# A change to a kernel

A Trainium2 kernel in Tile. Each change is traced through the code before it is run; then its result is given, and at the end why.

## The reference

~~~python
import math
import jax, jax.numpy as jnp
from jax import lax
import numpy as np
D_MODEL = 1024
BATCH = 1
SEQ = 256
DEPTH = 2
CHUNK = 64
N_META = 16
SSM_WIDTH = D_MODEL // 2
SSM_GROUP = 16
N_SSM_GROUPS = SSM_WIDTH // SSM_GROUP
SSM_STATE = 64
HEAD_DIM = 64
ATTN_HEADS = (D_MODEL // 2) // HEAD_DIM
ATTN_WIDTH = ATTN_HEADS * HEAD_DIM
Q_BLOCK = 128
D_FF = 2816
N_BRANCH = 2
RMS_EPS = 1e-6
DT_MIN, DT_MAX = 1e-3, 1e-1
IN_WIDTH = SSM_WIDTH + 3 * ATTN_WIDTH + ATTN_HEADS + N_BRANCH * D_MODEL
kernel_name = "hybrid_s5_fox_macaron_meta"
def rmsnorm(x, g):
    xf = x.astype(jnp.float32)
    y = xf * lax.rsqrt(jnp.mean(xf * xf, axis=-1, keepdims=True) + RMS_EPS)
    return (y * g.astype(jnp.float32)).astype(x.dtype)
def swiglu(h, w_gate, w_up, w_down):
    return (jax.nn.silu(h @ w_gate) * (h @ w_up)) @ w_down
def _complex_combine(left, right):
    a1r, a1i, b1r, b1i = left
    a2r, a2i, b2r, b2i = right
    return (a2r * a1r - a2i * a1i,
            a2r * a1i + a2i * a1r,
            a2r * b1r - a2i * b1i + b2r,
            a2r * b1i + a2i * b1r + b2i)
def s5_mixer(u, a_re, a_im, log_dt, b_re, b_im, c_re, c_im, d_skip, w_glu):
    f32 = jnp.float32
    bsz, L, _ = u.shape
    ug = u.astype(f32).reshape(bsz, L, N_SSM_GROUPS, SSM_GROUP)
    dt = jnp.exp(log_dt.astype(f32))[:, None]
    lam_re = a_re.astype(f32)
    lam_im = a_im.astype(f32)
    mag = jnp.exp(lam_re * dt)
    ab_re = mag * jnp.cos(lam_im * dt)
    ab_im = mag * jnp.sin(lam_im * dt)
    den = lam_re * lam_re + lam_im * lam_im
    n_re = ab_re - 1.0
    coef_re = (n_re * lam_re + ab_im * lam_im) / den
    coef_im = (ab_im * lam_re - n_re * lam_im) / den
    bu_re = jnp.einsum('blgc,gpc->blgp', ug, b_re.astype(f32))
    bu_im = jnp.einsum('blgc,gpc->blgp', ug, b_im.astype(f32))
    bb_re = coef_re * bu_re - coef_im * bu_im
    bb_im = coef_re * bu_im + coef_im * bu_re
    a_r = jnp.broadcast_to(ab_re, bb_re.shape)
    a_i = jnp.broadcast_to(ab_im, bb_im.shape)
    _, _, h_re, h_im = lax.associative_scan(_complex_combine, (a_r, a_i, bb_re, bb_im), axis=1)
    y = (jnp.einsum('blgp,gcp->blgc', h_re, c_re.astype(f32))
         - jnp.einsum('blgp,gcp->blgc', h_im, c_im.astype(f32))
         + d_skip.astype(f32).reshape(N_SSM_GROUPS, SSM_GROUP) * ug)
    y = jax.nn.gelu(y.reshape(bsz, L, SSM_WIDTH)).astype(u.dtype)
    z = y @ w_glu
    return z[..., :SSM_WIDTH] * jax.nn.sigmoid(z[..., SSM_WIDTH:])
def forgetting_attention(q, k, v, f_logit):
    L = q.shape[1]
    log_f = jax.nn.log_sigmoid(f_logit.astype(jnp.float32))
    cum = jnp.cumsum(log_f, axis=1).transpose(0, 2, 1)
    scale = HEAD_DIM ** -0.5
    outs = []
    for start in range(0, L, Q_BLOCK):
        end = min(start + Q_BLOCK, L)
        qb = q[:, start:end]
        kb = k[:, :end]
        vb = v[:, :end]
        s = jnp.einsum('bqhd,bkhd->bhqk', qb, kb).astype(jnp.float32) * scale
        s = s + cum[:, :, start:end, None] - cum[:, :, None, :end]
        causal = jnp.arange(end)[None, :] <= jnp.arange(start, end)[:, None]
        s = jnp.where(causal, s, -jnp.inf)
        p = jax.nn.softmax(s, axis=-1)
        outs.append(jnp.einsum('bhqk,bkhd->bqhd', p.astype(v.dtype), vb))
    return jnp.concatenate(outs, axis=1)
def setup_inputs(seed: int = 0) -> dict:
    key = jax.random.key(seed)
    ks = iter(jax.random.split(key, 40))
    f32 = jnp.float32
    def nrm(shape, scale):
        return jax.random.normal(next(ks), shape, f32) * scale
    def gain(shape):
        return 1.0 + nrm(shape, 0.02)
    G, P, C = N_SSM_GROUPS, SSM_STATE, SSM_GROUP
    x = jax.random.normal(next(ks), (BATCH, SEQ, D_MODEL), f32)
    meta = nrm((N_META, D_MODEL), 1.0)
    g_ffn1 = gain((DEPTH, D_MODEL))
    w1_gate = nrm((DEPTH, D_MODEL, D_FF), D_MODEL ** -0.5)
    w1_up = nrm((DEPTH, D_MODEL, D_FF), D_MODEL ** -0.5)
    w1_down = nrm((DEPTH, D_FF, D_MODEL), D_FF ** -0.5)
    g_mix = gain((DEPTH, D_MODEL))
    w_in = nrm((DEPTH, D_MODEL, IN_WIDTH), D_MODEL ** -0.5)
    b_gate = nrm((DEPTH, N_BRANCH * D_MODEL), 0.02)
    b_f = 2.0 + nrm((DEPTH, ATTN_HEADS), 0.5)
    n_idx = jnp.arange(P, dtype=f32)
    ssm_a_re = -0.5 + nrm((DEPTH, G, P), 0.01)
    ssm_a_im = math.pi * n_idx + nrm((DEPTH, G, P), 0.01)
    ssm_log_dt = jax.random.uniform(next(ks), (DEPTH, G), f32,
                                    minval=math.log(DT_MIN), maxval=math.log(DT_MAX))
    ssm_b_re = nrm((DEPTH, G, P, C), (2.0 * C) ** -0.5)
    ssm_b_im = nrm((DEPTH, G, P, C), (2.0 * C) ** -0.5)
    ssm_c_re = nrm((DEPTH, G, C, P), (2.0 * P) ** -0.5 * 4.0)
    ssm_c_im = nrm((DEPTH, G, C, P), (2.0 * P) ** -0.5 * 4.0)
    ssm_d = nrm((DEPTH, SSM_WIDTH), 1.0)
    w_glu = nrm((DEPTH, SSM_WIDTH, 2 * SSM_WIDTH), SSM_WIDTH ** -0.5)
    w_br_a = nrm((DEPTH, SSM_WIDTH, D_MODEL), SSM_WIDTH ** -0.5)
    w_br_b = nrm((DEPTH, ATTN_WIDTH, D_MODEL), ATTN_WIDTH ** -0.5)
    w_o = nrm((DEPTH, D_MODEL, D_MODEL), D_MODEL ** -0.5)
    g_ffn2 = gain((DEPTH, D_MODEL))
    w2_gate = nrm((DEPTH, D_MODEL, D_FF), D_MODEL ** -0.5)
    w2_up = nrm((DEPTH, D_MODEL, D_FF), D_MODEL ** -0.5)
    w2_down = nrm((DEPTH, D_FF, D_MODEL), D_FF ** -0.5)
    g_final = gain((D_MODEL,))
    return {"x": x, "meta": meta,
            "g_ffn1": g_ffn1, "w1_gate": w1_gate, "w1_up": w1_up, "w1_down": w1_down,
            "g_mix": g_mix, "w_in": w_in, "b_gate": b_gate, "b_f": b_f,
            "ssm_a_re": ssm_a_re, "ssm_a_im": ssm_a_im, "ssm_log_dt": ssm_log_dt,
            "ssm_b_re": ssm_b_re, "ssm_b_im": ssm_b_im, "ssm_c_re": ssm_c_re, "ssm_c_im": ssm_c_im,
            "ssm_d": ssm_d, "w_glu": w_glu, "w_br_a": w_br_a, "w_br_b": w_br_b, "w_o": w_o,
            "g_ffn2": g_ffn2, "w2_gate": w2_gate, "w2_up": w2_up, "w2_down": w2_down,
            "g_final": g_final}
def reference(x, meta, g_ffn1, w1_gate, w1_up, w1_down, g_mix, w_in, b_gate, b_f,
              ssm_a_re, ssm_a_im, ssm_log_dt, ssm_b_re, ssm_b_im, ssm_c_re, ssm_c_im,
              ssm_d, w_glu, w_br_a, w_br_b, w_o, g_ffn2, w2_gate, w2_up, w2_down, g_final):
    bsz = x.shape[0]
    h = jnp.concatenate([jnp.broadcast_to(meta[None].astype(x.dtype), (bsz, N_META, D_MODEL)), x], axis=1)
    L = h.shape[1]
    o_u = 0
    o_q = o_u + SSM_WIDTH
    o_k = o_q + ATTN_WIDTH
    o_v = o_k + ATTN_WIDTH
    o_f = o_v + ATTN_WIDTH
    o_g = o_f + ATTN_HEADS
    for l in range(DEPTH):
        h = h + 0.5 * swiglu(rmsnorm(h, g_ffn1[l]), w1_gate[l], w1_up[l], w1_down[l])
        n = rmsnorm(h, g_mix[l])
        z = n @ w_in[l]
        u = z[..., o_u:o_q]
        q = z[..., o_q:o_k].reshape(bsz, L, ATTN_HEADS, HEAD_DIM)
        k = z[..., o_k:o_v].reshape(bsz, L, ATTN_HEADS, HEAD_DIM)
        v = z[..., o_v:o_f].reshape(bsz, L, ATTN_HEADS, HEAD_DIM)
        f_logit = z[..., o_f:o_g] + b_f[l]
        gates = jax.nn.sigmoid(z[..., o_g:] + b_gate[l])
        y_a = s5_mixer(u, ssm_a_re[l], ssm_a_im[l], ssm_log_dt[l], ssm_b_re[l], ssm_b_im[l],
                       ssm_c_re[l], ssm_c_im[l], ssm_d[l], w_glu[l])
        y_b = forgetting_attention(q, k, v, f_logit).reshape(bsz, L, ATTN_WIDTH)
        merged = gates[..., :D_MODEL] * (y_a @ w_br_a[l]) + gates[..., D_MODEL:] * (y_b @ w_br_b[l])
        h = h + merged @ w_o[l]
        h = h + 0.5 * swiglu(rmsnorm(h, g_ffn2[l]), w2_gate[l], w2_up[l], w2_down[l])
    return rmsnorm(h[:, N_META:], g_final)
_drawn_inputs = setup_inputs
def setup_inputs(seed=0):
    import zlib
    import numpy as np
    out = dict(_drawn_inputs(seed))
    spreads = {}
    factors = {'g_ffn1': 4.446,
     'g_mix': 5.09,
     'b_gate': 8.0,
     'ssm_a_re': 8.0,
     'g_ffn2': 5.161,
     'g_final': 2.793}
    for name, (base, spread) in spreads.items():
        noise = np.random.default_rng([zlib.crc32(name.encode()), seed]).standard_normal(out[name].shape)
        drawn = base * np.exp(spread * noise) if base else spread * noise
        out[name] = __import__('jax').numpy.asarray(drawn.astype(out[name].dtype))
    for name, factor in factors.items():
        out[name] = (out[name] * factor).astype(out[name].dtype)
    return out
~~~

## The kernel

This version passes the check below. Parts that the changes do not touch are left out, as marked.

~~~python
import numpy as np
import concourse.bacc as bacc
import concourse.bass as bass
import concourse.tile as tile
from concourse import bass_utils, mybir
F32 = mybir.dt.float32
F32R = mybir.dt.float32r
I32 = mybir.dt.int32
AF = mybir.ActivationFunctionType
ALU = mybir.AluOpType
AX = mybir.AxisListType
PSUM = bass.MemoryType.PSUM
P = 128
D = 1024
KD = D // P
SEQ = 256
NMETA = 16
T = SEQ + NMETA
DFF = 2816
NF = DFF // P
DEPTH = 2
HEADS = 8
HD = 64
NJ = 16
TS = T // 2
EPS = 1e-6
LEAD = 4
RAW = 4
SMALL = 200
FFN_BUDGET = 900.0
QKV_BUDGET = 1600.0
GATE_BUDGET = 3000.0
LATE_BUDGET = 2600.0
EARLY_B = 0
LATE_GATES = 16
MID = 6
WARM = 10
START = 8
BLOCK = 1024
MASKED = -float(2.0 ** 100)
O_U, O_Q, O_K, O_V, O_F, O_G = 0, 512, 1024, 1536, 2048, 2056
MAGIC = 12582912.0
TOKB = ((0, NMETA), (NMETA, P), (NMETA + P, P))
PCOL = {}
def _pcols():
    n = 0
    for name, w in (("g1", KD), ("gm", KD), ("g2", KD), ("bg", 16), ("bf", 1), ("d", 4)):
        for l in range(DEPTH):
            PCOL[name, l] = n
            n += w
    PCOL["gf", 0] = n
    n += KD
    for name in ("are", "aim", "ldt"):
        PCOL[name, 0] = n
        n += DEPTH * NJ
    return n
NPAR = _pcols()
C_L, C_R, C_SEL = 0, 3, 6
R_ID, R_MASK, R_MASK0 = 0, P, 2 * P
NCONST, NCONSTR = 14, 2 * P + NMETA
def layer_units():
    ffn = [KD * P] * (2 * NF) + [8 * P, 8 * P, 6 * P] * KD
    mix = [KD * P] * 4 + [KD * 32] + [KD * P] * 28 + [KD * P] * (4 + 4 + 4 + 8)
    return ffn + mix + ffn
def plan():
    units = layer_units() * DEPTH
    blocks, where, off = [], [], 0
    for i, w in enumerate(units):
        if i > 4 and blocks and blocks[-1][1] + w <= BLOCK:
            blocks[-1][1] += w
        else:
            blocks.append([off, w])
        where.append((len(blocks) - 1, blocks[-1][1] - w, w))
        off += w
    return blocks, where, off
BLOCKS, WHERE, NCOL = plan()
class Slots:
    def __init__(self, pool, tag, n, shape):
        self.pool, self.tag, self.shape = pool, tag, shape
        self.free, self.held, self.count = list(range(n)), {}, 0
    def take(self, dt=F32):
        i = self.free.pop(0)
        self.count += 1
        t = self.pool.tile(self.shape, dt, tag=f"{self.tag}{i}", name=f"{self.tag}{i}_{self.count}", bufs=1)
        self.held[id(t)] = (i, t)
        return t
    def give(self, *tiles):
        for t in tiles:
            self.free.append(self.held.pop(id(t))[0])
class Tiles:
    def __init__(self, slots, n, dt=F32):
        self.slots = slots
        self.t = [slots.take(dt) for _ in range((n + 3) // 4)]
    def __call__(self, i, n=1):
        t = self.t[i // 4]
        return t[:, i % 4] if n == 1 else t[:, i % 4 : i % 4 + n]
    def give(self):
        self.slots.give(*self.t)
class Weights:
    def __init__(self, nc, pool, dram):
        self.nc, self.pool, self.dram = nc, pool, dram
        self.raw, self.part = {}, {}
        self.nb = self.nh = self.nl = self.nu = 0
    def load(self):
        if self.nb >= len(BLOCKS):
            return
        off, w = BLOCKS[self.nb]
        t = self.pool.tile([P, BLOCK], F32, tag="raw", name=f"raw{self.nb}", bufs=RAW)
        src = self.dram[off * P : (off + w) * P].rearrange("(p n) -> p n", p=P)
        self.nc.sync.dma_start(t[:, :w], src)
        self.raw[self.nb] = t
        self.nb += 1
    def high(self, parts=1):
        i, nc = self.nh, self.nc
        if i >= len(WHERE):
            return
        b, c, w = WHERE[i]
        while self.nb <= min(b + RAW - 1, len(BLOCKS) - 1):
            self.load()
        r = self.raw[b][:, c : c + w]
        hi = self.pool.tile([P, D], F32R, tag="wh", name=f"wh{i}", bufs=LEAD + 1)
        for c in range(0, w, w // parts):
            nc.scalar.copy(hi[:, c : c + w // parts], r[:, c : c + w // parts])
        self.part[i] = (hi, r)
        self.nh += 1
    def low(self, parts=1):
        i, nc = self.nl, self.nc
        if i >= len(WHERE):
            return
        w = WHERE[i][2]
        hi, r = self.part[i]
        lo = self.pool.tile([P, D], F32R, tag="wl", name=f"wl{i}", bufs=LEAD)
        for c in range(0, w, w // parts):
            k = slice(c, c + w // parts)
            nc.vector.tensor_sub(lo[:, k], r[:, k], hi[:, k].bitcast(F32))
        self.part[i] = (hi, lo)
        self.nl += 1
    def take(self):
        hi, lo = self.part.pop(self.nu)
        self.nu += 1
        return hi, lo
def body(tc, nc, ins, out):
    v, s, pe = nc.vector, nc.scalar, nc.tensor
    with (
        tc.tile_pool(name="const", bufs=1) as cp,
        tc.tile_pool(name="w", bufs=1) as wp,
        tc.tile_pool(name="m4", bufs=1) as mp,
        tc.tile_pool(name="tmp", bufs=1) as tp,
        tc.tile_pool(name="ps", bufs=1, space=PSUM) as pp,
        tc.tile_pool(name="b2", bufs=1, space=PSUM) as bp,
        tc.manual_schedule(),
    ):
        names = iter(range(10**6))
        halves = Slots(mp, "m", 17, [P, 4, T])
        banks = Slots(pp, "ps", 6, [P, 512])
        temps = Slots(tp, "t", 6, [P, T])
        bank, tmp = banks.take, temps.take
        def big(n, dt=F32):
            return Tiles(halves, n, dt)
        def buf(tag, bufs, shape, dt=F32):
            return tp.tile(shape, dt, tag=tag, name=f"{tag}{next(names)}", bufs=bufs)
        W = Weights(nc, wp, ins["wts"])
        h = cp.tile([P, KD, T], F32, name="h")
        par = cp.tile([P, NPAR], F32, name="par")
        con = cp.tile([P, NCONST], F32, name="con")
        nc.scalar.dma_start(par, ins["par"])
        for d in range(0, KD, 2):
            nc.sync.dma_start(h[:, d : d + 2], ins["hT"][:, d : d + 2])
            if d in (0, 4):
                W.load()
        nc.gpsimd.dma_start(con, ins["con"])
        rcon = cp.tile([P, NCONSTR], F32R, name="rcon")
        identr, ident = rcon[:, R_ID : R_ID + P], rcon[:, R_ID : R_ID + P].bitcast(F32)
        ones = cp.tile([P, P], F32, name="ones")
        v.memset(ones, 1.0)
        eps = cp.tile([P, 1], F32, name="eps")
        v.memset(eps, EPS)
        s.activation(buf("nbf", 2, [P, 1]), eps, AF.Copy, scale=eps)
        acc = cp.tile([P, T], F32, name="acc")
        rstd = cp.tile([P, T], F32, name="rstd")
        def pc(name, l, i=0, n=1):
            c = PCOL[name, l] + i
            return par[:, c : c + n]
        state = {"tick": 0, "bg": None, "credit": 0.0, "budget": FFN_BUDGET}
        queue, tails, mids = [], [], []
        tail = tails.append
        def later(n, fn):
            queue.append((state["tick"] + n, fn))
        def due(limit):
            while True:
                for i, (t, fn) in enumerate(queue):
                    if t <= limit:
                        queue.pop(i)
                        fn()
                        break
                else:
                    return
        def background(all_of_it=False):
            g = state["bg"]
            state["credit"] = min(state["credit"], 0.0) + state["budget"]
            while g is not None and (all_of_it or state["credit"] > 0):
                c = next(g, None)
                if c is None:
                    state["bg"] = g = None
                elif c < 0:
                    return
                else:
                    state["credit"] -= c
        def tick():
            state["tick"] += 1
            pump = not state.pop("pumped", False)
            if pump:
                W.high()
            due(state["tick"])
            if pump:
                W.low()
            background()
            while tails:
                tails.pop(0)()
        def flush():
            due(10**9)
            while tails:
                tails.pop(0)()
        def finish_background():
            while state["bg"] is not None or mids:
                background(True)
                for fn in [mids.pop(0) for _ in range(len(mids))]:
                    fn()
                due(state["tick"] + 1)
        def unit(ps, hi, lo, c0, ks, xh, xl, k0, t0, first=True, last=True, l0=0, width=P):
            n = T - t0
            ks = range(ks) if isinstance(ks, int) else ks
            for i in ks:
                if len(mids) and i == MID:
                    for fn in [mids.pop(0) for _ in range(len(mids))]:
                        fn()
                a, b = (w[:, c0 + i * width : c0 + (i + 1) * width] for w in (hi, lo))
                mh, ml = xh(k0 + i)[:, t0:], xl(l0 + k0 + i)[:, t0:]
                pe.matmul(ps[:width, :n], lhsT=a, rhs=mh, start=first and i == ks[0], stop=False)
                pe.matmul(ps[:width, :n], lhsT=a, rhs=ml, start=False, stop=False)
                pe.matmul(ps[:width, :n], lhsT=b, rhs=mh, start=False, stop=last and i == ks[-1])
        def group(specs, early, kts, xh, xl, t0, l0=0):
            for i, (ps, hi, lo, c0) in enumerate(specs):
                unit(ps, hi, lo, c0, early, xh, xl, 0, t0, True, False, l0)
                if i == 0:
                    W.high()
                    W.low()
                    state["pumped"] = True
            for ps, hi, lo, c0 in specs:
                unit(ps, hi, lo, c0, range(early, kts), xh, xl, 0, t0, False, True, l0)
        def split(hi, lo, x, then=None, when=None):
            s.copy(hi, x)
            def low():
                v.tensor_sub(lo, x, hi.bitcast(F32))
                if then is not None:
                    then()
            if when is None:
                later(1, low)
            else:
                when(low)
        def norm_in(d, gname, l, hh, hl, t0):
            x, g = h[:, d, t0:], pc(gname, l, d)
            a, b = hh(d)[:, t0:], hl(d)[:, t0:]
            s.activation(a, x, AF.Copy, scale=g)
            def low():
                v.scalar_tensor_tensor(b, x, g, a.bitcast(F32), ALU.mult, ALU.subtract)
            later(1, low)
        def square(d, t0):
            q = acc if d == 0 else tmp()
            s.activation(q[:, t0:], h[:, d, t0:], AF.Square)
            def add():
                v.tensor_add(acc[:, t0:], acc[:, t0:], q[:, t0:])
                temps.give(q)
            if d:
                later(1, add)
        def norm_scale(t0):
            ps = bank()
            pe.matmul(ps[:, : T - t0], lhsT=ones, rhs=acc[:, t0:], start=True, stop=True)
            def root():
                r = tmp()
                s.activation(r[:, t0:], ps[:, : T - t0], AF.Sqrt, bias=eps, scale=1.0 / D)
                v.reciprocal(rstd[:, t0:], r[:, t0:])
                temps.give(r)
                banks.give(ps)
            later(1, root)
        def ffn(hh, hl, t0, finish, opening=None, closing=None):
            n = T - t0
            ah, al = big(NF, F32R), big(NF, F32R)
            for f in range(NF):
                pg, pu = bank(), bank()
                if f == 0:
                    early = KD - 1 if opening is None else KD - 2
                    group([(pg, *W.take(), 0), (pu, *W.take(), 0)], early, KD, hh, hl, t0)
                    if opening is None:
                        norm_scale(t0)
                    else:
                        opening()
                    tick()
                else:
                    unit(pg, *W.take(), 0, KD, hh, hl, 0, t0)
                    tick()
# ... lines 302 to 304 left out
                def e1(pg=pg, pu=pu, f=f):
# ... lines 306 to 310 left out
                    def e2():
                        v.tensor_mul(y[:, :n], y[:, :n], pu[:, :n])
                        banks.give(pu)
                        s.copy(ah(f)[:, t0:], y[:, :n])
                        def e3():
                            v.tensor_sub(al(f)[:, t0:], y[:, :n], ah(f)[:, t0:].bitcast(F32))
                            temps.give(y)
                        later(1, e3)
                    later(1, e2)
                later(4 if f == 0 and opening is not None else 1, e1)
                tick()
            hh.give()
# ... lines 323 to 332 left out
                def e(ps=ps, d=d):
                    t = tmp()
                    v.tensor_mul(t[:, t0:], ps[:, :n], rstd[:, t0:])
                    banks.give(ps)
                    v.scalar_tensor_tensor(h[:, d, t0:], t[:, t0:], 0.5, h[:, d, t0:], ALU.mult, ALU.add)
                    temps.give(t)
                    finish(d)
# ... lines 340 to 344 left out
        ssm = {n: cp.tile([P, N2], F32, name=f"ssm_{n}") for n in ("mag", "er", "ei", "kr", "ki")}
        def small(name):
            return tp.tile([P, N2], F32, tag=f"s_{name}", name=f"s_{name}{next(names)}", bufs=1)
        def exp_small(dst, x, a, n, r):
# ... lines 349 to 363 left out
            i = tp.tile([P, N2], I32, tag="s_i", name=f"s_i{next(names)}", bufs=1)
# ... lines 365 to 441 left out
        E = cp.tile([P, 2, NJ, TS + 1], F32, name="E")
        Bh = cp.tile([P, 2, 4, P], F32R, name="Bh")
        Bl = cp.tile([P, 2, 4, P], F32R, name="Bl")
        Cx = cp.tile([P, 4, NJ, 32], F32, name="Cx")
        Dh = cp.tile([P, 4, P], F32R, name="Dh")
        Dl = cp.tile([P, 4, P], F32R, name="Dl")
        def ssm_tables(l):
# ... lines 449 to 493 left out
            while n <= TS:
                m = min(n, TS + 1 - n)
                step = 4 if m > 48 else NJ
                for j in range(0, NJ, step):
                    jj = slice(j, j + step)
# ... lines 499 to 544 left out
        def ssm_branch(l, uh, ul, yr, t0, ready):
            n = T - t0
            def bu(j):
                pb = bp.tile([P, 2, 512], F32, tag="b2", name=f"bu{next(names)}")
                m, q = divmod(j, 4)
                rows = slice(32 * q, 32 * q + 32)
                for r in range(2):
                    a, b, x, y = Bh[rows, r, m, :], Bl[rows, r, m, :], uh(m)[rows], ul(m)[rows]
                    pe.matmul(pb[:, r, :T], lhsT=a, rhs=x, start=True, stop=False)
                    pe.matmul(pb[:, r, :T], lhsT=a, rhs=y, start=False, stop=False)
                    pe.matmul(pb[:, r, :T], lhsT=b, rhs=x, start=False, stop=True)
                return pb
# ... lines 557 to 572 left out
            def turn(dst, x, j):
                d = dst.rearrange("p (k r) t -> p k r t", k=2)
                for a, tab in ((0, E[:, :, j, 1:][:, :, ::-1]), (TS, E[:, :, j, :TS])):
                    v.tensor_tensor(
                        d[:, :, :, a : a + TS], x[:, :, a : a + TS].unsqueeze(1).to_broadcast([P, 2, 2, TS]),
                        tab.unsqueeze(2).to_broadcast([P, 2, 2, TS]), ALU.mult,
                    )
                    yield 635
            pbs = {}
            def ask(j):
                mids.append(lambda: pbs.__setitem__(j, bu(j)))
            def shut(m, qt):
                def finish():
                    if not banks.free:
                        mids.append(finish)
                        return
                    ps = out_m(m, qt)
                    halves.give(*qt)
                    def store():
                        s.copy(yr(m)[:, t0:], ps[:, :n])
                        stored.append(m)
                        banks.give(ps)
                    later(1, store)
# ... lines 596 to 633 left out
        met = cp.tile([P, NMETA], F32, name="met")
        fmet = cp.tile([P, P], F32, name="fmet")
        def mixer(l, hh, hl, t0, finish):
# ... lines 637 to 640 left out
            def scaled(ps, dst, lo, by=None):
                if by is None:
                    v.tensor_mul(dst[:, lo:], ps[:, : T - lo], rstd[:, lo:])
                else:
                    v.scalar_tensor_tensor(dst[:, lo:], ps[:, : T - lo], by, rstd[:, lo:], ALU.mult, ALU.mult)
                banks.give(ps)
            ready = set()
            def have_u(ps, m):
                u = tmp()
                scaled(ps, u, 0)
                def done():
                    temps.give(u)
                    ready.add(m)
                split(uh(m), ul(m), u, done)
            state["bg"] = ssm_branch(l, uh, ul, yr, t0, ready)
            state["budget"] = QKV_BUDGET
            for m in range(4):
                if m == 0:
                    first = [bank(), bank()]
                    group([(p, *W.take(), 0) for p in first], KD - 1, KD, hh, hl, 0)
                    norm_scale(0)
                ps = first[m] if m < 2 else bank()
                if m >= 2:
                    unit(ps, *W.take(), 0, KD, hh, hl, 0, 0)
                tick()
                later(1 if m else 2, lambda ps=ps, m=m: have_u(ps, m))
            psf = bank()
            unit(psf, *W.take(), 0, KD, hh, hl, 0, 0, width=32)
# ... lines 669 to 695 left out
                        def forget4():
                            for dst, z, k in ((cum_l, w, C_L), (cum_r, e, C_R)):
                                v.scalar_tensor_tensor(dst[:32], c, con[:32, k + 2 : k + 3], z, ALU.mult, ALU.add)
                            temps.give(*held, hi)
# ... lines 700 to 706 left out
            def turned(pt=pt):
                for b, (_, w) in enumerate(TOKB):
                    s.copy(rT[:w, b : b + 1], pt[:w, b * P : b * P + 1])
                banks.give(pt)
# ... lines 711 to 719 left out
                    def e2():
                        pt = bank()
                        for b, (o, w) in enumerate(TOKB):
                            pe.transpose(pt[:w, b * P : (b + 1) * P], t[:, o : o + w], ident)
                        def e3():
                            for b, (o, w) in enumerate(TOKB):
                                s.activation(
                                    vn[:w, b, m * P : (m + 1) * P], pt[:w, b * P : (b + 1) * P], AF.Copy,
                                    scale=rT[:w, b : b + 1],
                                )
                            banks.give(pt)
                        later(1, e3)
                    later(1, e2)
                later(1, e1)
            for m in range(8):
                ps = bank()
                lo = 0 if m < 4 else t0
                unit(ps, *W.take(), 0, KD, hh, hl, 0, lo)
                tick()
                dst = ks(m) if m < 4 else qs(m - 4)
                later(1, lambda ps=ps, dst=dst, lo=lo, by=None if m < 4 else 0.125: scaled(ps, dst, lo, by))
            heads, biases = {}, {}
            def scores_met():
                z = tmp()
                zz = z[:, :P].rearrange("p (m q) -> p m q", m=4)
                v.memset(z[:, :P], 0.0)
                for r0 in range(2):
                    rows = slice(r0 * HD, r0 * HD + HD)
                    v.tensor_copy(zz[rows, :, r0 * NMETA : (r0 + 1) * NMETA], qs(0, 4)[rows, :, :NMETA])
                x = tmp(F32R)
                v.tensor_tensor(
                    x[:32, :P].rearrange("p (h q) -> p h q", h=HEADS),
                    cum_l[:32, :NMETA].bitcast(F32).unsqueeze(1).to_broadcast([32, HEADS, NMETA]),
                    con[:32, C_SEL : C_SEL + HEADS].unsqueeze(2).to_broadcast([32, HEADS, NMETA]), ALU.mult,
                )
                def products():
                    ps = bank()
                    pe.matmul(ps[:, :NMETA], lhsT=x[:32, :P], rhs=cum_r[:32, :NMETA], start=True, stop=False)
                    pe.matmul(ps[:, :NMETA], lhsT=identr, rhs=rcon[:, R_MASK0 : R_MASK0 + NMETA], start=False, stop=False)
                    for m in range(4):
                        pe.matmul(
                            ps[32 * m : 32 * m + 32, :NMETA], lhsT=zz[:, m], rhs=ks(m)[:, :NMETA], start=False, stop=True
                        )
                    temps.give(x, z)
                    def soft():
                        mx, rs = buf("mx", 2, [P, 4]), buf("rs", 2, [P, 4])
                        v.reduce_max(mx[:, :1], ps[:, :NMETA], axis=AX.X, negate=True)
                        s.activation(met, ps[:, :NMETA], AF.Exp, bias=mx[:, :1], accum_out=rs[:, :1])
                        banks.give(ps)
                        def soft2():
                            v.reciprocal(rs[:, 1:2], rs[:, :1])
                            s.activation(met, met, AF.Copy, scale=rs[:, 1:2])
                            def flip():
                                pa = bank()
                                pe.transpose(pa[:NMETA, :P], met, ident)
                                def e():
                                    s.copy(fmet[:NMETA], pa[:NMETA, :P])
                                    banks.give(pa)
                                later(1, e)
                            mids.append(flip)
                        later(1, soft2)
                    later(1, soft)
                mids.append(products)
            def bias(hd):
                b = tmp(F32R)
                s.activation(b[:32], cum_r[:32].bitcast(F32), AF.Copy, scale=con[:32, C_SEL + hd : C_SEL + hd + 1])
                biases[hd] = b
            def scores(hd):
                m, r0 = divmod(hd, 2)
                rows = slice(r0 * HD, r0 * HD + HD)
                ps = bank()
                pt = buf("P", 3, [P, 2 * T - P])
                cols = {1: (T, NMETA + P), 2: (0, T)}
                sel = biases.pop(hd)
                for b in (1, 2):
                    o, w = TOKB[b]
                    c, nk = cols[b]
                    qc = slice(o, o + P)
                    dst = ps[:, c : c + nk]
                    pe.matmul(dst, lhsT=qs(m)[rows, qc], rhs=ks(m)[rows, :nk], start=True, stop=False)
                    dd = ps[:, c + o : c + nk]
                    pe.matmul(dd, lhsT=identr, rhs=rcon[:, R_MASK : R_MASK + P], start=False, stop=False)
                    pe.matmul(dst, lhsT=cum_l[:32, qc], rhs=sel[:32, :nk], start=False, stop=True)
                temps.give(sel)
                def soft():
                    mx, rs = buf("mx", 2, [P, 4]), buf("rs", 2, [P, 4])
                    for b in (1, 2):
                        c, nk = cols[b]
                        v.reduce_max(mx[:, b : b + 1], ps[:, c : c + nk], axis=AX.X, negate=True)
                    some = slice(1, 3)
                    for b in (1, 2):
                        c, nk = cols[b]
                        s.activation(
                            pt[:, c : c + nk], ps[:, c : c + nk], AF.Exp,
                            bias=mx[:, b : b + 1], accum_out=rs[:, b : b + 1],
                        )
                    banks.give(ps)
                    def soft2():
                        rc = buf("rc", 2, [P, 4])
                        v.reciprocal(rc[:, some], rs[:, some])
                        for b in (1, 2):
                            c, nk = cols[b]
                            s.activation(pt[:, c : c + nk], pt[:, c : c + nk], AF.Copy, scale=rc[:, b : b + 1])
                    later(1, soft2)
                later(1, soft)
                heads[hd] = (pt, cols)
            def flip(hd):
                pt, cols = heads[hd]
                pa, pb = bank(), bank()
                for b in (1, 2):
                    o, w = TOKB[b]
                    c = cols[b][0]
                    pe.transpose(pa[:NMETA, o : o + w], pt[:w, c : c + NMETA], ident[:w, :w])
                pe.transpose(pb[:, 0:P], pt[:, T + NMETA : T + NMETA + P], ident)
                pe.transpose(pb[:, P : 2 * P], pt[:, NMETA : NMETA + P], ident)
                pe.transpose(pb[:, 2 * P : 3 * P], pt[:, NMETA + P : T], ident)
                def e():
                    fa = buf("fa", 2, [P, T])
                    fb = buf("fb", 2, [P, 3 * P])
                    s.copy(fa[:NMETA, NMETA:], pa[:NMETA, NMETA:T])
                    s.copy(fb, pb[:, : 3 * P])
                    banks.give(pa, pb)
                    heads[hd] = (fa, fb)
                later(1, e)
            def values(m):
                ps = bank()
                pair = []
                for r0 in range(2):
                    hd = 2 * m + r0
                    pair.append((slice(r0 * HD, r0 * HD + HD), slice(hd * HD, hd * HD + HD), *heads.pop(hd)))
                if t0 == 0:
                    for r0 in range(2):
                        rows, cc = pair[r0][:2]
                        q = fmet[:NMETA, (2 * m + r0) * NMETA : (2 * m + r0 + 1) * NMETA]
                        pe.matmul(ps[rows, :NMETA], lhsT=vn[:NMETA, 0, cc], rhs=q, start=True, stop=True)
                for rows, cc, fa, fb in pair:
                    pe.matmul(ps[rows, NMETA:T], lhsT=vn[:NMETA, 0, cc], rhs=fa[:NMETA, NMETA:], start=True, stop=False)
                for rows, cc, fa, fb in pair:
                    pe.matmul(ps[rows, NMETA + P : T], lhsT=vn[:, 2, cc], rhs=fb[:, 2 * P :], start=False, stop=False)
                for rows, cc, fa, fb in pair:
                    pe.matmul(ps[rows, NMETA:T], lhsT=vn[:, 1, cc], rhs=fb[:, : 2 * P], start=False, stop=True)
                def e():
                    split(yb(m)[:, t0:], yb(4 + m)[:, t0:], ps[:, t0:T], lambda: banks.give(ps), tail)
                later(1, e)
            def gelus():
                for m in stored:
                    y = yr(m)[:, t0:]
                    s.activation(y, y, AF.Gelu_apprx_tanh)
                    split(ya(m)[:, t0:], ya(4 + m)[:, t0:], y)
                stored.clear()
            bias(0)
            yb = big(8, F32R)
            gB, gA = big(8), None
            for i in range(16):
                state["budget"] = GATE_BUDGET if i < 11 else LATE_BUDGET
                if i == 8:
                    qs.give()
                    ks.give()
                    gA = big(8)
                g, m = (gB, i) if i < 8 else (gA, i - 8)
                ps = bank()
                unit(ps, *W.take(), 0, KD, hh, hl, 0, t0)
                tick()
                def e(ps=ps, dst=g(m)[:, t0:], late=i >= 16 - LATE_GATES):
                    if late:
                        s.copy(dst, ps[:, :n])
                    else:
                        v.tensor_mul(dst, ps[:, :n], rstd[:, t0:])
                    banks.give(ps)
                later(1, e)
                if 5 <= i < 12 and i % 2 == 1:
                    values((i - 5) // 2)
                if 3 <= i < 11:
                    flip(i - 3)
                if i < 8:
                    scores(i)
                    if i == 0 and t0 == 0:
                        scores_met()
                if i < 7:
                    bias(i + 1)
            hh.give()
            hl.give()
            flush()
            gate_todo = [(gB, 8, m) for m in range(8)] + [(gA, 0, m) for m in range(8)]
            def gates(k):
                for g, o, m in gate_todo[:k]:
                    if (m if o else 8 + m) >= 16 - LATE_GATES:
                        v.tensor_mul(g(m)[:, t0:], g(m)[:, t0:], rstd[:, t0:])
                    s.activation(g(m)[:, t0:], g(m)[:, t0:], AF.Sigmoid, bias=pc("bg", l, o + m))
                del gate_todo[:k]
            def branch_b(i):
                hi, lo = W.take()
                for k in range(2):
                    ps = bank()
                    unit(ps, hi, lo, k * 512, 4, yb, yb, 0, t0, l0=4)
                    def e(ps=ps, d=2 * i + k):
                        v.tensor_mul(gB(d)[:, t0:], ps[:, :n], gB(d)[:, t0:])
                        banks.give(ps)
                    later(2, e)
                gates(1)
                tick()
            ya = big(8, F32R)
            gelus()
            for i in range(EARLY_B):
                branch_b(i)
            finish_background()
            state["budget"] = FFN_BUDGET
            flush()
            gelus()
            flush()
            for x in (uh, ul, yr):
                x.give()
            zg = big(8, F32R)
            for m in range(4):
                if m == 0:
                    specs = []
                    for _ in range(2):
                        hi, lo = W.take()
                        specs += [(bank(), hi, lo, 0), (bank(), hi, lo, 512)]
                    group(specs, 3, 4, ya, ya, t0, 4)
                elif m > 1:
                    hi, lo = W.take()
                    specs = [(bank(), hi, lo, 0), (bank(), hi, lo, 512)]
                    for x in specs:
                        unit(*x, 4, ya, ya, 0, t0, l0=4)
                p2, p1 = (x[0] for x in specs[2 * (m == 1) :][:2])
                def e(p1=p1, p2=p2, m=m):
                    t = tmp()
                    s.activation(t[:, :n], p2[:, :n], AF.Sigmoid)
                    def e2():
                        v.tensor_mul(t[:, :n], t[:, :n], p1[:, :n])
                        banks.give(p1, p2)
                        split(zg(m)[:, t0:], zg(4 + m)[:, t0:], t[:, :n], lambda: temps.give(t))
                    later(1, e2)
                tick()
                later(1, e)
                gates(3)
            flush()
            ya.give()
            mh, ml = big(8, F32R), big(8, F32R)
            for i in range(4):
                if i + EARLY_B < 4:
                    branch_b(i + EARLY_B)
                hi, lo = W.take()
                specs = [(bank(), hi, lo, 0), (bank(), hi, lo, 512)]
                if i == 0:
                    group(specs, 3, 4, zg, zg, t0, 4)
                else:
                    for x in specs:
                        unit(*x, 4, zg, zg, 0, t0, l0=4)
                for k in range(2):
                    def e(ps=specs[k][0], d=2 * i + k):
                        t = tmp()
                        v.tensor_mul(t[:, :n], ps[:, :n], gA(d)[:, t0:])
                        banks.give(ps)
                        v.tensor_add(t[:, :n], t[:, :n], gB(d)[:, t0:])
                        split(mh(d)[:, t0:], ml(d)[:, t0:], t[:, :n], lambda: temps.give(t))
                    later(2, e)
                gates(1)
                tick()
            flush()
            yb.give()
            zg.give()
            gA.give()
            gB.give()
            first = [bank(), bank()]
            group([(p, *W.take(), 0) for p in first], 6, KD, mh, ml, t0)
            for d in range(8):
                ps = first[d] if d < 2 else bank()
                if d >= 2:
                    unit(ps, *W.take(), 0, KD, mh, ml, 0, t0)
                def e(ps=ps, d=d):
                    v.tensor_add(h[:, d, t0:], ps[:, :n], h[:, d, t0:])
                    banks.give(ps)
                    finish(d)
                tick()
                later(1, e)
            mh.give()
            ml.give()
            flush()
        warm = bank()
        for i in range(WARM):
            pe.matmul(warm[:, :P], lhsT=ones, rhs=ones, start=i == 0, stop=i == WARM - 1)
        banks.give(warm)
        hh, hl = big(KD, F32R), big(KD, F32R)
        for d in range(KD):
            norm_in(d, "g1", 0, hh, hl, 0)
            state["tick"] += 1
            due(state["tick"])
            if d == 1:
                W.high(2)
                W.low(2)
            elif d == 5:
                W.high(2)
                W.low(2)
        flush()
        W.high()
        W.high()
        W.low()
        def constants():
            slot = halves.take()
            raw = slot.rearrange("p a t -> p (a t)")[:, :NCONSTR]
            nc.gpsimd.dma_start(raw, ins["conr"])
            def rounded():
                s.copy(rcon, raw)
                halves.give(slot)
            later(2, rounded)
        def setup_then_tables():
            yield from ssm_setup()
            yield from ssm_tables(0)
        def squares():
            for d in range(KD):
                later(d // 3, lambda d=d: square(d, 0))
            due(state["tick"])
            later(START, constants)
            later(START, lambda: state.update(bg=setup_then_tables()))
        rows, ms, rms = [], [], buf("rms", 1, [P, 4])
        def prepare():
            both = bp.tile([P, 2, 512], F32, tag="b2", name="rows0")
            rows.append((both[:, 0], both[:, 1]))
            rows.append((bank(), bank()))
            s.activation(rms[:, 2:3], eps, AF.Sqrt)
        def final(d):
            t0 = NMETA
            x, q, g = tmp(), acc if d == 0 else tmp(), pc("gf", 0, d)
            s.activation(q[:, t0:], h[:, d, t0:], AF.Square)
            if d < KD - 1:
                s.activation(x[:, t0:], h[:, d, t0:], AF.Copy, scale=g)
            else:
                v.tensor_scalar(x[:, t0:], h[:, d, t0:], g, None, ALU.mult)
            def turn():
                if 0 < d < KD - 1:
                    v.tensor_add(acc[:, t0:], acc[:, t0:], q[:, t0:])
                if d == KD - 2:
                    ms.extend((bank(), bank()))
                if d >= KD - 2:
                    y = q if d == KD - 1 else acc
                    for b in range(2):
                        pe.matmul(
                            ms[b][:, :1], lhsT=y[:, TOKB[b + 1][0] : TOKB[b + 1][0] + P], rhs=ones[:, :1],
                            start=d == KD - 2, stop=d == KD - 1,
                        )
                for b in range(2):
                    o = TOKB[b + 1][0]
                    pe.transpose(rows[b][d // 4][:, d % 4 * P : d % 4 * P + P], x[:, o : o + P], ident)
                if d:
                    temps.give(q)
                temps.give(x)
            later(1, turn)
        for l in range(DEPTH):
            last = l == DEPTH - 1
            t0 = NMETA if last else 0
            nh = []
            def fin(gname, ll, lo):
                def f(d):
                    if not nh:
                        nh.extend((big(KD, F32R), big(KD, F32R)))
                    norm_in(d, gname, ll, nh[0], nh[1], lo)
                    square(d, lo)
                return f
            ffn(hh, hl, 0, fin("gm", l, 0), squares if l == 0 else None)
            finish_background()
            hh, hl = nh
            nh = []
            mixer(l, hh, hl, t0, fin("g2", l, t0))
            hh, hl = nh
            nh = []
            if not last:
                state["bg"] = ssm_tables(l + 1)
                ffn(hh, hl, t0, fin("g1", l + 1, 0))
                hh, hl = nh
            else:
                ffn(hh, hl, t0, final, None, prepare)
        for b in range(2):
            s.activation(rms[:, b : b + 1], ms[b][:, :1], AF.Sqrt, bias=eps, scale=1.0 / D)
        v.reciprocal(rms[:, :2], rms[:, :2])
        o = [halves.take().rearrange("p a t -> p (a t)")[:, : 2 * 512].rearrange("p (b c) -> p b c", b=2) for _ in range(2)]
        for b in range(2):
            v.tensor_scalar(o[0][:, b], rows[b][0], rms[:, b : b + 1], None, ALU.mult)
            s.activation(o[1][:, b], rows[b][1], AF.Copy, scale=rms[:, b : b + 1])
            nc.sync.dma_start(out[b * P : (b + 1) * P, :512], o[0][:, b])
        nc.scalar.dma_start(out[:, 512:].rearrange("(b p) c -> p b c", b=2), o[1])
def _tiles(w):
    k, c = w.shape
    return w.reshape(k // P, P, c // P, P).transpose(2, 1, 0, 3)
def _stream(inp):
    out = np.empty(NCOL * P, np.float32)
    units = []
    def put(a):
        units.append(np.ascontiguousarray(a).reshape(P, -1))
    def ffn(wg, wu, wd):
        g, u, d = _tiles(wg), _tiles(wu), _tiles(wd)
        for f in range(NF):
            put(g[f])
            put(u[f])
        for i in range(KD):
            for a, b in ((0, 8), (8, 16), (16, 22)):
                put(d[i][:, a:b])
    def pair(w, c):
        t = _tiles(w)
        for a, b in c:
            put(np.concatenate([t[a], t[b]], axis=1))
    for l in range(DEPTH):
        ffn(inp["w1_gate"][l], inp["w1_up"][l], inp["w1_down"][l])
        w = inp["w_in"][l]
        for a in _tiles(w[:, O_U : O_U + 512]):
            put(a)
        put(np.tile(w[:, O_F : O_F + HEADS], (1, 32 // HEADS)).reshape(KD, P, 32).transpose(1, 0, 2))
        for o in (O_V, O_K, O_Q, O_G + D, O_G + D + 512, O_G, O_G + 512):
            for a in _tiles(w[:, o : o + 512]):
                put(a)
        for i in range(EARLY_B):
            pair(inp["w_br_b"][l], [(2 * i, 2 * i + 1)])
        pair(inp["w_glu"][l], [(4 + i, i) for i in range(4)])
        for i in range(4):
            if i + EARLY_B < 4:
                pair(inp["w_br_b"][l], [(2 * (i + EARLY_B), 2 * (i + EARLY_B) + 1)])
            pair(inp["w_br_a"][l], [(2 * i, 2 * i + 1)])
        for a in _tiles(inp["w_o"][l]):
            put(a)
        ffn(inp["w2_gate"][l], inp["w2_up"][l], inp["w2_down"][l])
    assert [u.shape[1] for u in units] == layer_units() * DEPTH
    i = 0
    for off, w in BLOCKS:
        c, blk = 0, out[off * P : (off + w) * P].reshape(P, w)
        while c < w:
            blk[:, c : c + units[i].shape[1]] = units[i]
            c += units[i].shape[1]
            i += 1
    return out
def _params(inp):
    par = np.zeros((P, NPAR), np.float32)
    def put(name, l, a):
        par[:, PCOL[name, l] : PCOL[name, l] + a.shape[1]] = a
    for l in range(DEPTH):
        for name, key in (("g1", "g_ffn1"), ("gm", "g_mix"), ("g2", "g_ffn2"), ("bg", "b_gate"), ("d", "ssm_d")):
            put(name, l, inp[key][l].reshape(-1, P).T)
        put("bf", l, np.tile(inp["b_f"][l], P // HEADS)[:, None])
    put("gf", 0, inp["g_final"].reshape(-1, P).T)
    put("are", 0, inp["ssm_a_re"].reshape(DEPTH * NJ, P).T)
    put("aim", 0, inp["ssm_a_im"].reshape(DEPTH * NJ, P).T)
    put("ldt", 0, np.repeat(inp["ssm_log_dt"][:, :, None], 64, axis=2).reshape(DEPTH * NJ, P).T)
    return par
def _consts():
    c, r = np.zeros((P, NCONST), np.float32), np.zeros((P, NCONSTR), np.float32)
    i = np.arange(P)
    r[:, R_ID : R_ID + P] = np.eye(P)
    r[:, R_MASK : R_MASK + P] = np.where(i[None, :] <= i[:, None], 0.0, MASKED)
# ... lines 1168 to 1178 left out
def _ssm_mats(inp):
    B = np.zeros((DEPTH, P, 2, 4, P), np.float32)
    C = np.zeros((DEPTH, P, 2, NJ, 32), np.float32)
    for r, (kb, kc) in enumerate((("ssm_b_re", "ssm_c_re"), ("ssm_b_im", "ssm_c_im"))):
        for gi in range(2):
            b = inp[kb].reshape(DEPTH, 4, 4, 2, 64, 16)[:, :, :, gi]
            for q in range(4):
                rows = slice(q * 32 + gi * 16, q * 32 + gi * 16 + 16)
                B[:, rows, r, :, gi * 64 : gi * 64 + 64] = b[:, :, q].transpose(0, 3, 1, 2)
            c = inp[kc].reshape(DEPTH, NJ, 2, 16, 64)[:, :, gi]
            C[:, gi * 64 : gi * 64 + 64, r, :, gi * 16 : gi * 16 + 16] = c.transpose(0, 3, 1, 2)
    return B, C
def kernel(**inputs):
    inp = {k: np.asarray(a) for k, a in inputs.items()}
    B, C = _ssm_mats(inp)
# ... lines 1194 to 1204 left out
    ins = {
        k: nc.dram_tensor(k, a.shape, mybir.dt.from_np(a.dtype), kind="ExternalInput").ap()
        for k, a in arrays.items()
    }
    out = nc.dram_tensor("out", (SEQ, D), F32, kind="ExternalOutput").ap()
# ... lines 1210 to 1217 left out
~~~

## The check

Each version is built for the chip and then run in the instruction-level simulator with its race detector on. The run must end, and the outputs must be finite and agree with the reference within bounds. A version can fail by a data race, a semaphore race, a deadlock, NaN or inf, wrong values, a read of memory that it has not written, or a refusal by the build. The simulator fills memory that was never written with NaN and refuses most reads of bytes that still belong to an earlier tile. Tile gives a tile its slot at its first write; tiles of one tag take their slots in the order in which the code first writes them, while other ready work may be reordered; a deadlock over slots is found when the kernel is built.

## Change 1, to the kernel above

~~~diff
--- before.py
+++ after.py
@@ -29,9 +29,9 @@
 SMALL = 200
 FFN_BUDGET = 900.0
 QKV_BUDGET = 1600.0
-GATE_BUDGET = 3000.0
+GATE_BUDGET = 2700.0
 LATE_BUDGET = 2600.0
-EARLY_B = 0
+EARLY_B = 2
 LATE_GATES = 16
 MID = 6
 WARM = 10
@@ -916,7 +916,7 @@
                         v.tensor_mul(gB(d)[:, t0:], ps[:, :n], gB(d)[:, t0:])
                         banks.give(ps)
                     later(2, e)
-                gates(1)
+                gates(2 if i < EARLY_B else 1)
                 tick()
             ya = big(8, F32R)
             gelus()
@@ -974,7 +974,7 @@
                         banks.give(ps)
                         v.tensor_add(t[:, :n], t[:, :n], gB(d)[:, t0:])
                         split(mh(d)[:, t0:], ml(d)[:, t0:], t[:, :n], lambda: temps.give(t))
-                    later(2, e)
+                    later(1, e)
                 gates(1)
                 tick()
             flush()
~~~

### Trace

1. The diff, hunk by hunk.
   - `GATE_BUDGET` 3000 to 2700: less background work per tick for gate trips 0 to 10.
   - `EARLY_B` 0 to 2: `branch_b(0)` and `branch_b(1)` run before `finish_background()`. They touch `yb`, `gB`, two PSUM banks each, and the `wh`/`wl` tags. The host stream order and the condition `i + EARLY_B < 4` follow the constant.
   - `gates(2 if i < EARLY_B else 1)`: two gates per early branch.
   - `later(2, e)` to `later(1, e)` for the `w_br_a` evacuation: reads `ps`, `gA`, `gB`, and writes `mh`, `ml` and a temp.

2. Does the weight order still match? `_stream` puts pairs (0,1) and (2,3) of `w_br_b`, then four `w_glu` pairs, then br_b(4,5), br_a(0,1), br_b(6,7), br_a(2,3), br_a(4,5), br_a(6,7). The kernel takes branch_b(0), branch_b(1), four glu units, branch_b(2), br_a 0, branch_b(3), br_a 1, br_a 2, br_a 3. These agree. Every moved unit is 1024 wide, so `layer_units` and `BLOCKS` stand.

3. Does the prefetch stay ahead? At the start `nh`=4 and `nl`=3. The first group takes two and pumps once, giving 5 and 4; the second tick gives 6 and 5 with `nu`=2. Steady state is therefore low 3 ahead and high 4 ahead. An early branch takes unit u and ticks: high u+4 reuses the slot of u-1 among 5, and low u+3 reuses that of u-1 among 4. Readers of u-1 are already written. The glu group takes two, pumps once, skips one tick, and m=1 pumps without a take. Lead is restored.

4. Is `yb` complete before the early matmuls? `values(0..3)` run at i=5, 7, 9, 11. Their `e` writes the high part, and `low` goes to `tails`. The `flush()` before `gate_todo` runs `due(10**9)` and then the tails, so all eight parts are written.

5. Are gates sigmoided before `branch_b` multiplies? Call the tick number T. `branch_b(0)` queues its `e` for T+2, then `gates(2)` scales and activates gB 0 and 1. `branch_b(1)` does gB 2 and 3, and its tick runs the first pair of products. The glu loop does 4 × 3 = 12 more, reaching 16. gB 4..7 and all of gA precede branches 2 and 3. The raw copies into `g` were flushed earlier, and `rstd` is not rewritten until the next norm.

6. Can the shortened delay read an unmultiplied `gB`? For i=0, d=0,1 were finished early. For i=1, d=2,3 likewise. For i=2, d=4,5 come from `branch_b(2)`, run in trip 0. For i=3, d=6,7 come from `branch_b(3)`: queued in trip 1 at tick S for S+2, executed by that trip's second tick, two trips before the reader. No reader comes ahead of its product.

7. Do temps suffice? Trip 2's tick takes two and queues two `low`s for the next tick. In trip 3 those stand ahead of the new `e`s in `queue`, so they give back before the next two are taken. Six slots cover this, and even four held would fit. The final flush empties them before `mh` is used by `w_o`.

8. Do banks run out? Early: 2 held, then 4; the second tick gives 2 back. Could `finish` meet no bank in `finish_background()`? It requeues itself, and `due(state["tick"] + 1)` runs the second branch's `e`, which is queued exactly one tick ahead. Glu's first group needs 4 of 6 after a flush. The last loop holds at most 4.

9. Does slower background disturb the gate loop? The worst trip start holds values 1, flip 2, scores 1, old ps 1, plus the new ps: 6. `finish` tests `banks.free` and defers. When it gets a bank in `unit`, its `store` is due in the same trip's tick, before the next flip or scores asks. `products` falls at i=1, with few banks held.

10. Half slots: before `hh` is freed, hh, hl, uh, ul, yr, qs, ks, yb, gB come to about 13 of 17 visible; gA replaces qs and ks. After that hh and hl give 4 and ya takes 2. `ssm_branch` and `out_m` are partly left out, so `qt`'s demand cannot be totalled. `branch_b`'s `unit` has 4 steps and never reaches `MID`, so requests queued in `mids` simply wait for `finish_background`.

11. Late `stored` entries from early ticks are picked up by the second `gelus()`, after `finish_background` and `flush`, and before `ya` is read.

12. Forecast: no fault found on the printed lines. The riskiest new access is the early in-place product on `gB`, closed by `gates(2)` being written before the tick that runs it. The remaining doubt is the background's unseen slot use under the new pace. A pass is expected.

Verdict before the run: it passes the check (chance of passing: 88 in 100).

### Result

The version passed the check.

## Why change 1 passed

A near version gave wrong values:

~~~text
output 0 (1, 256, 1024): relative error 3.813e-01 (under 2e-2 is asked for); farthest at (0, 215, 504): 0.5992345809936523 for 6.461771011352539
~~~

From that version to this one:

~~~diff
--- before.py
+++ after.py
@@ -917,5 +917,5 @@
                         banks.give(ps)
                     later(2, e)
-                gates(1)
+                gates(2 if i < EARLY_B else 1)
                 tick()
             ya = big(8, F32R)
~~~

The place most likely to break is the in-place product in `branch_b`, `v.tensor_mul(gB(d)[:, t0:], ps[:, :n], gB(d)[:, t0:])`, which is right only after `gates` has scaled and sigmoided that `gB` block. The rule comes from the code: the queued `e` runs in the order written, and Tile orders the accesses it is given. It cannot know that the sigmoid should come first.

Let branch 0 start at tick T. It queues d = 0, 1 for T+2, and branch 1 queues d = 2, 3 for T+3. With `gates(2 if i < EARLY_B else 1)`, gB 0 to 3 are activated before the second early tick. Branch 1's products then run in `finish_background()` or the `flush()` after it, before the glu loop's `gates(3)`.

In the near version `gates(1)` activates only gB 0 and 1 by then. Blocks 2 and 3 are multiplied by raw gate projections, and the first `gates(3)` then scales the products, adds the bias and takes their sigmoid. Two of eight merged blocks per layer are wrong yet finite, and `w_o` spreads them over every column. That fits a relative error of 3.813e-01 with no race reported. The two versions differ only in that line.

On a chip. No chip run of this version is shown, and a pass in the simulator leaves that open.

The trace in hindsight. The forecast was right. Step 5 decided it: 2 + 2 early gates cover gB 0 to 3, and 4 × 3 = 12 more reach 16. Step 8 places branch 1's products in `due(state["tick"] + 1)`, one tick ahead, before any glu gate. Step 6 recounts correctly: d = 4, 5 are multiplied in trip 0 and d = 6, 7 in trip 1, ahead of readers in trips 2 and 3.

Step 10 rested on left-out lines for the slot demand of `ssm_branch` and `out_m`. The pass settles that doubt for the build and simulator with these budgets.

To carry over. When consumers are moved earlier than a loop that prepares their operands a few per step, count how many operands are prepared before each deferred consumer runs, including those run by a flush between the loops.
